# A change to a kernel

A Trainium2 kernel in raw Bass. Each change is traced through the code before it is run; then its result is given, and at the end why.

## The inputs

From the reference program:

~~~python
D_MODEL = 1024
BATCH = 1
SEQ = 512
DEPTH = 1
DEC_BATCH = 1
DEC_SEQ = 64
PAST_LEN = 512
CHUNK = 64
SB_HEAD_DIM = 64
SB_HEADS = D_MODEL // 128
SB_WIDTH = SB_HEADS * SB_HEAD_DIM
SB_QBLOCK = 128
LRU_WIDTH = D_MODEL // 2
LRU_BLOCKS = 8
LRU_BLOCK_DIM = LRU_WIDTH // LRU_BLOCKS
LRU_C = 8.0
CONV_W = 4
SSM_INNER = D_MODEL // 2
SSM_HEAD_DIM = 64
SSM_HEADS = SSM_INNER // SSM_HEAD_DIM
SSM_GROUPS = 2
SSM_HPG = SSM_HEADS // SSM_GROUPS
SSM_STATE = 128
SSM_CONV_DIM = SSM_INNER + 2 * SSM_GROUPS * SSM_STATE
MIX_WIDTH = SB_WIDTH + LRU_WIDTH + SSM_INNER
N_BRANCH = 3
IN_SPLITS = (SB_WIDTH, 2 * SB_WIDTH, 3 * SB_WIDTH,
             3 * SB_WIDTH + LRU_WIDTH, 3 * SB_WIDTH + 2 * LRU_WIDTH,
             3 * SB_WIDTH + 2 * LRU_WIDTH + SSM_INNER,
             3 * SB_WIDTH + 2 * LRU_WIDTH + SSM_INNER + SSM_CONV_DIM)
IN_PROJ_WIDTH = IN_SPLITS[-1] + SSM_HEADS
N_EXPERT_GROUPS = 4
EXPERTS_PER_GROUP = 8
N_EXPERTS = N_EXPERT_GROUPS * EXPERTS_PER_GROUP
~~~

The reference program's inputs, by name, type and shape:

~~~text
x_prompt: float32 [1, 512, 1024]
x_sample: float32 [1, 64, 1024]
cache_sb_k: float32 [1, 1, 512, 8, 64]
cache_sb_v: float32 [1, 1, 512, 8, 64]
state_lru_conv: float32 [1, 1, 3, 512]
state_lru_h: float32 [1, 1, 512]
state_ssm_conv: float32 [1, 1, 3, 1024]
state_ssm_h: float32 [1, 1, 8, 64, 128]
g_mix: float32 [1, 1024]
w_in: float32 [1, 1024, 4104]
w_gate: float32 [1, 1024, 3072]
b_gate: float32 [1, 3072]
w_branch_out: float32 [1, 1536, 1024]
w_out: float32 [1, 1024, 1024]
lru_conv_w: float32 [1, 4, 512]
lru_conv_b: float32 [1, 512]
lru_w_a: float32 [1, 8, 64, 64]
lru_b_a: float32 [1, 512]
lru_w_x: float32 [1, 8, 64, 64]
lru_b_x: float32 [1, 512]
lru_lambda: float32 [1, 512]
ssm_conv_w: float32 [1, 4, 1024]
ssm_conv_b: float32 [1, 1024]
ssm_dt_bias: float32 [1, 8]
ssm_a_log: float32 [1, 8]
ssm_d: float32 [1, 8]
ssm_norm_g: float32 [1, 512]
g_ffn: float32 [1, 1024]
w_router_group: float32 [1, 1024, 4]
b_router_group: float32 [1, 4]
w_router_expert: float32 [1, 1024, 32]
b_router_expert: float32 [1, 32]
w_expert_gate: float32 [1, 32, 1024, 512]
w_expert_up: float32 [1, 32, 1024, 512]
w_expert_down: float32 [1, 32, 512, 1024]
g_final: float32 [1024]
~~~

## The kernel

This version passes the check below. Parts that the changes do not touch are left out, as marked.

~~~python
from contextlib import ExitStack
import concourse.bass as bass
from concourse import mybir
F32 = mybir.dt.float32
F32R = mybir.dt.float32r
I32 = mybir.dt.int32
U32 = mybir.dt.uint32
ALU = mybir.AluOpType
ACT = mybir.ActivationFunctionType
AXX = mybir.AxisListType.X
P = 128
D = 1024
# ... lines 13 to 16 left out
HALF = T // 2
KD = D // P
# ... lines 19 to 21 left out
HD = 64
PAIRS = HEADS // 2
KB = SEQ // P
# ... lines 25 to 33 left out
SAMP = SEQ + GAP
# ... lines 35 to 43 left out
DE = D // 2
# ... lines 45 to 69 left out
for _b in range(3):
    for _c in range(KD):
        UNITS += [("gate", _b * D + _c * P)]
# ... lines 73 to 78 left out
UIX = {u: i for i, u in enumerate(UNITS)}
# ... lines 80 to 96 left out
for _b in range(3):
    for _c in range(KD):
        for _h in range(2):
            ITEMS += [("g", _c, _h, UIX[("gate", _b * D + _c * P)], 0, _b),
# ... lines 101 to 106 left out
for _i, _it in enumerate(ITEMS):
    IDX[(_it[0],) + _it[1:3] + _it[5:]] = _i
FIRST_OF, LAST_OF = {}, {}
for _i, _it in enumerate(ITEMS):
# ... lines 111 to 116 left out
SLOT, BEFORE, ARRIVAL = {0: 0, 1: FIRST_SLOT, 2: FIRST_SLOT + 1}, {0: None, 1: None, 2: None}, {0: 1, 1: 1, 2: 1}
# ... lines 118 to 136 left out
SPLIT_AT = {u: FIRST_OF[u] - AHEAD for u, v in enumerate(UNITS) if u > 0 and (v[0] != "branch" or v[1] > 0)}
# ... lines 138 to 141 left out
SPLIT_NO = {u: NVP + n for n, u in enumerate(SPLITS)}
# ... lines 143 to 203 left out
for _i, _s in enumerate((26, 28)):
    job(MIX1 + _s, "mix_split", 1, _i)
for _t, _s in enumerate((34, 40, 48, 56, 63)):
# ... lines 207 to 240 left out
def trunk_and_experts(nc, a, o):
    ctx = ExitStack()
    with ctx:
        def sb(name, shape, dt=F32):
            return ctx.enter_context(nc.sbuf_tensor(name, shape, dt))
        def ps(name, shape):
            return ctx.enter_context(nc.psum_tensor(name, shape, F32))
# ... lines 248 to 302 left out
        def pair_r(s, part, k):
            v = ring_r if s < NSLOT else early_r
            s %= NSLOT
            return v[:, 2 * s + part:2 * s + part + 3:2, k, :]
# ... lines 307 to 331 left out
        first = region("first", cut[0], 2 * 2048, F32)
        first_r = region("first_r", cut[0], 2 * 2048).rearrange("p (s k n) -> p s k n", s=4, k=KD)
        for s in range(2):
            raw.append(first[:, 2048 * s:2048 * s + 1024].rearrange("p (k n) -> p k n", k=KD))
# ... lines 336 to 381 left out
        w_u = at(wexp_off + 8192, 2 * KD, DE)
        w_d = at(wexp_off + 16384, 2 * (DE // P), D)
# ... lines 384 to 414 left out
        rank, first, twice, place, col, side, is_over, div = (at(take(2 * NT), NT, 2) for _ in range(8))
# ... lines 416 to 422 left out
        xT = at(take(D), KD, P)
        hidT = at(take(DE), DE // P, P)
        gate_t = at(take(DE), DE)
        hid = at(take(DE), DE)
        y_off = take(D)
        w_g = [at(wexp_off, 2 * KD, DE), at(take(2 * KD * DE), 2 * KD, DE)]
        assert cut[0] <= front
        y_high = region("y_high", y_off, D)
        y_rest = region("y_rest", g_ffn_off, D)
        over_high = region("over_high", u2_off, D)
        over_rest = region("over_rest", u2_off + D, D)
        over_hot = region("over_hot", u2T_off + D, NT * P)
        over_place = at(merged_off + D, 2 * NT, P)
        over_col, over_weight = (at(merged_off + D + 2 * NT * (P + OPAIRS * i), 2 * NT, OPAIRS) for i in range(2))
        square = [at(wexp_off + 16384 + 512 * i, 512) for i in range(2 * NT)]
        cs = [small]
        def tiny(*dims):
            n = 1
            for d in dims:
                n *= d
            cs[0] += n
            assert cs[0] <= small + SMALL
            return at(cs[0] - n, *dims)
        w_dt_h = tiny(KD * 8)
        ssq = tiny(8)
        rstd = tiny(8)
        sp_x, sp_e, sp_u, sp_l, sp_m, sp_p = (tiny(44) for _ in range(6))
        dt_sb = sp_x[:, 0:40].rearrange("p (t h) -> p t h", t=NT)
        a_exp = tiny(8)
        dA = tiny(NT, 8)
        ls4 = tiny(WT)
        ls4n = tiny(WT)
        acs = tiny(8)
        ea = tiny(8)
        cd = tiny(8)
        ssy = tiny(2)
        rsy = tiny(2)
        ss2 = tiny(8)
        rs2 = tiny(8)
        w_r = tiny(KD, 36)
        w_dt_hr = region("w_dt_high_r", small, KD * 8).rearrange("p (k n) -> p k n", k=KD)
        w_dt_rr = region("w_dt_rest_r", w_dt_off, KD * 8).rearrange("p (k n) -> p k n", k=KD)
        w_sel = tiny(NT, 2)
        ss3 = tiny(2, NT)
        rs3 = tiny(8)
        rev = tiny(NE)
        iota_f = tiny(NE)
        tok_id = tiny(NT).bitcast(I32)
        iota_i = tiny(NE).bitcast(I32)
        tok_f = tiny(NT)
        tab = tiny(NPC).bitcast(I32)
        slot_tok = tiny(NPC)
        slot_weight = tiny(NPC)
        weight_now = tiny(1)
        idx_now = tiny(1).bitcast(I32)
        over_total = tiny(1).bitcast(I32)
        over_expert = tiny(OVB).bitcast(I32)
        assert cs[0] <= small + SMALL
        pj = ps("pj", [P, 2, 512])
        za = ps("za", [P, 2, 512])
        zb = ps("zb", [P, 2, 512])
        zz = [za, zb]
        oa = ps("oa", [P, 512])
        ms = ps("ms", [P, 512])
        def add_bank(k):
            return (pj, zb)[k % NBANK // 2][:, k % 2, :]
        u2d = nc.dram_tensor("u2d", (T, D), F32, kind="Internal").ap()
        names = """
            route_ps route_in routed mix_high mix_rest vp_in consts gmix_in ut_u ut_h high_r rest_r wdt_r
            gb_zero par_in bc_in kp_in par_up ssq_r var_r std_r xn_r pe_par xt_ps ut_r pj_full pj_act pj_dve
            kp_ps kp_r ko_ps ko_r dt_ps dt_raw dt_r z_r nab_r ln_e l_r sp_r zw_r s_sum w_r_ o_r o_out
            masked conv_c silu_t silu_r turn_ps turn_r lruw_in lruw_z lru_ps lru_tr lru_ac lru_gt lru_m2
            lru_mu lru_h ob_r hs_ps hs_r td_r dec_ps acs_r d_r ea_r em_r e_r m_r xdt_r xdd_r tz_r mix_ps
            hcd_r h_r y0_r y1_r y2_r yg_r ssy_r vy_r sy_r yn_r yt_ps oc_r so_ps so_r so_out v_out tl_out
            tl_ps tl_r gm_r gains_in u2_r u2t_ps u2t_r lg_ps lg_r ids_r fexp_in fexp_r idx_r idx_seen over_c xg_in
            xt2_ps xt2_a xt2_d wu_in wd_in gate_done up_done gate_th gate_mul hid_r hidt_ps hidt_r down_a
            down_b yh_r yl_r hot_r sc_ps sc_r over_ps over_r fin_r fin_out dve_c pool_c sp_dve sp_act lru_pool side_dma""".split()
        S = {n: sem(n) for n in names}
        x_in = [sem(f"x_in{t}") for t in range(NT)]
        wg_in = [sem(f"wg_in{s}") for s in range(2)]
# ... lines 503 to 508 stand in the diff
            e, v = DRAINED[n]
            return S["pj_act"] if e == 0 else S["pj_dve"], v
        def wait_drained(eng, n):
            s, v = drained(n)
            eng.wait_ge(s, v)
        def rows(ap, lo, n):
            return ap.rearrange("l (r p) -> (l r) p", p=P)[lo:lo + n, :]
        def att_view(buf, u):
            kind, hp, kb = ATT[u]
            if kind == "p":
                return buf[:, :, 0:SEQ - kb * P]
            return buf[0:P if kb < KB else DEC, :, 0:PAIRS * DEC]
        def mix_part(br, i):
            if br == 1:
                return slice(2 * i, 2 * i + 2), slice(0, T)
            return slice(0, WT), slice(TT[i][0], TT[i][0] + TT[i][1])
        def tw_cols(t):
            o0, n = TT[t]
            lo = o0 if t < NT - 1 else SAMP
            return lo, n
        block = ctx.enter_context(nc.Block())
        @block.sync
        def _(sp):
            def reload_x(t):
                o0, n = TT[t]
                src = a["x_prompt"][0, o0:o0 + n, :] if t < NT - 1 else a["x_sample"][0]
                sp.dma_start(h[0:n, t, :], src).then_inc(x_in[t], 16)
            for t, (o0, n) in enumerate(TT):
                src = a["x_prompt"][0, o0:o0 + n, :] if t < NT - 1 else a["x_sample"][0]
                sp.dma_start(x0[0:n, t, :], src).then_inc(x_in[t], 16)
                if t == 1:
                    for c in range(2):
                        sp.dma_start(v_raw[:, :, 256 * c:256 * (c + 1)],
                                     a["w_in"][0, :, 1024 + 256 * c:1280 + 256 * c].rearrange("(k p) n -> p k n", p=P)
                                     ).then_inc(unit_in[3 * c], 16)
            for u, unit in enumerate(UNITS):
                if u == 0:
                    continue
                if u == 3:
                    sp.wait_ge(unit_in[1], 16)
                    sp.wait_ge(unit_in[2], 16)
                    sp.dma_start(kp_raw, a["cache_sb_k"][0, 0].rearrange("(b p) h d -> p b (h d)", p=P)
                                 ).then_inc(S["kp_in"], 16)
                    sp.dma_start(vp_sb, a["cache_sb_v"][0, 0].rearrange("(b p) h d -> p b (h d)", p=P)
                                 ).then_inc(S["vp_in"], 16)
                if BEFORE[u] is not None:
                    sp.wait_ge(S["pj_full"], LAST_OF[BEFORE[u]] + 1)
                if u == OUT_EARLY:
                    sp.wait_ge(S["mix_rest"], 2 + NT)
                    sp.wait_ge(S["pj_full"], MIX1 + 8 * KD)
                    sp.wait_ge(S["so_out"], 32)
                    sp.wait_ge(S["tl_out"], 16 * 6)
                if u == OUTU + 2:
                    sp.wait_ge(S["pj_full"], IDX[("g", KD - 1, 1, 2)] + 1)
                    reload_x(0)
                if unit[0] == "branch":
                    src = a["w_branch_out"][0, unit[1] * W:(unit[1] + 1) * W, 256 * unit[2]:256 * unit[2] + 256]
                    dst = (raw4 if unit[1] else ring4)[SLOT[u]]
                else:
                    w = a[{"in": "w_in", "gate": "w_gate", "out": "w_out"}[unit[0]]]
                    src = w[0, :, unit[1]:unit[1] + P]
                    dst = raw[SLOT[u]]
                sp.dma_start(dst, src.rearrange("(k p) n -> p k n", p=P)).then_inc(unit_in[SLOT[u]], 16)
            for t in range(1, NT):
# ... lines 573 to 587 stand in the diff
            sp.wait_ge(S["so_out"], 32)
            sp.wait_ge(S["tl_out"], 16 * 6)
            load("gate", None, 0, EPAIRS)
            sp.wait_ge(S["pj_full"], NITEM)
            load("up", None, 0, EPAIRS)
            load("down", None, 0, EPAIRS)
            sp.wait_ge(S["xg_in"], 16)
            load("gate", None, 1, 1 + EPAIRS, 1)
            with sp.Fori(0, EPAIRS // 2 - 1) as ii:
                for turn in range(2):
                    i = 2 * ii + turn
                    load("gate", i + 2, i + 2, i + 2 + EPAIRS, turn)
                    load("up", i + 1, i + 1, i + 1 + EPAIRS)
                    load("down", i + 1, i + 1, i + 1 + EPAIRS)
            last = EPAIRS - 1
            load("up", last, last, last + EPAIRS)
            load("down", last, last, last + EPAIRS)
            sp.wait_ge(S["routed"], 3)
            total = sp.value_load(over_total[0:1, 0:1], min_val=0, max_val=OVB)
            with ExitStack() as more:
                for j in range(OPAIRS):
                    more.enter_context(sp.If(total > j))
                    ids = [sp.value_load(over_expert[0:1, c:c + 1], min_val=0, max_val=NE - 1)
                           for c in (j, j + OPAIRS)]
                    load("gate", EPAIRS + j, *ids, turn=(EPAIRS + j) % 2)
                    load("up", EPAIRS + j, *ids)
                    load("down", EPAIRS + j, *ids)
            for t, (o0, n) in enumerate(TT):
                sp.wait_ge(S["fin_r"], t + 1)
                dst = o["y_p"][0, o0:o0 + n, :] if t < NT - 1 else o["y_s"][0]
                sp.dma_start(dst, h[0:n, t, :]).then_inc(S["fin_out"], 16)
            sp.wait_ge(S["fin_out"], 16 * NT)
            for name, n in (("v_out", 2), ("tl_out", 6), ("so_out", 2)):
                sp.wait_ge(S[name], 16 * n)
            for s in range(2):
                sp.wait_ge(ko_out[s], 16 * ((NT + 1 - s) // 2))
                sp.wait_ge(u2_out[s], 16 * ((NT + 1 - s) // 2))
        @block.tensor
        def _(pe):
            def gain_turn():
                pe.wait_ge(S["gmix_in"], 16)
                pe.transpose(ms[:, 0:KD], st_a[0:KD, :], ident[0:KD, 0:KD]).then_inc(S["pe_par"], 1)
            def params(_):
                pe.wait_ge(S["consts"], 7)
                pe.wait_ge(S["par_in"], 16 * (len(PAR_ROWS) + 2))
                pe.wait_ge(S["par_up"], 1)
                pe.transpose(ms[:, 0:NPAR], st_a[0:NPAR, :], ident[0:NPAR, 0:NPAR])
                pe.transpose(oa[:, 0:NST], st_b[0:NST, :], ident[0:NST, 0:NST]).then_inc(S["pe_par"], 1)
            def x_turn(t):
                n = TT[t][1]
                z = zz[t % 2]
                if t == 0:
                    pe.wait_ge(S["consts"], 1)
                pe.wait_ge(S["xn_r"], t + 1)
                if t >= 2:
                    pe.wait_ge(S["ut_u"], t - 1)
                for k in range(KD):
                    m = pe.transpose(z[:, k // 4, (k % 4) * P:(k % 4) * P + n], x0[0:n, t, k * P:(k + 1) * P],
                                     ident[0:n, 0:n])
                m.then_inc(S["xt_ps"], 1)
            def product(out, left, right, k, last=KD):
                pe.matmul(out, left[0], right[0], start=k == 0, stop=False)
                pe.matmul(out, left[0], right[1], start=False, stop=False)
                return pe.matmul(out, left[1], right[0], start=False, stop=k == last - 1)
            def item(n):
                it = ITEMS[n]
                kind, c, hh, u, ct = it[:5]
                if n >= 2:
                    wait_drained(pe, n - 2)
                if kind == "v":
                    pe.wait_ge(S["ut_r"], hh + 1)
                s = SLOT.get(u)
                if u in SPLIT_NO:
                    pe.wait_ge(S["rest_r"], SPLIT_NO[u + 1 if kind in "zo" else u] + 1)
                elif u is not None and kind != "v":
                    pe.wait_ge(unit_in[s], 16 * ARRIVAL[u])
                cols = slice(hh * HALF, (hh + 1) * HALF)
                bank = pj[:, n % 2, :]
                if kind == "b":
                    br = it[5]
# ... lines 668 to 685 left out
                elif kind == "v":
                    o0, rows_n = TT[hh]
                    half = slice(256 * c, 256 * (c + 1))
                    for k in range(KD):
# ... lines 690 to 692 left out
                        m = product(bank[0:rows_n, 0:256], (uh, ur), (v_high[:, k, half], v_rest[:, k, half]), k)
# ... lines 694 to 710 left out
            def past_keys(i):
                if i == 0:
                    pe.wait_ge(S["kp_in"], 16)
# ... lines 714 to 729 left out
            def dt_turn(_):
                wait_drained(pe, IDX[("dt", 0, 1)])
                pe.wait_ge(S["ko_r"], NT)
                for t, (o0, n) in enumerate(TT):
# ... lines 734 to 759 left out
            def att_after(u):
# ... lines 761 to 763 left out
                first = kb == (KB - 1 if kind == "p" else KB)
                if not first or kind == "d":
# ... lines 766 to 768 left out
                if kind == "p":
                    n = SEQ - kb * P
                    for e in range(2):
                        if not first:
# ... lines 773 to 776 left out
                else:
                    n = P if kb < KB else DEC
                    w = PAIRS * DEC
                    for e in range(2):
                        if not first:
# ... lines 782 to 786 left out
            def att_values(u):
                kind, hp, kb = ATT[u]
                w = att_a[u % 2]
                if u == 0:
                    wait_drained(pe, IDX[("v", 1, NT - 1)])
                    pe.wait_ge(S["vp_in"], 16)
# ... lines 793 to 821 left out
            def ssm_turn(t):
                lo, n = tw_cols(t)
# ... lines 824 to 829 left out
                for j in range(6):
                    z = ms if j < WT else oa
                    m = pe.transpose(z[0:n, (j % WT) * P:(j % WT + 1) * P], xconv[:, j, lo:lo + n], ident)
# ... lines 833 to 844 left out
            def ssd_decay(c):
# ... lines 846 to 859 left out
                lo, _ = tw_cols(c)
                for g in range(GROUPS):
                    m = pe.matmul(zb[0:n, 0, g * n:(g + 1) * n], xconv[:, 4 + g, lo:lo + n],
                                  xconv[:, 6 + g, lo:lo + n], start=True, stop=True)
                m.then_inc(S["dec_ps"], 1)
            def ssd_mix(c):
                o0, n = TT[c]
                lo, _ = tw_cols(c)
# ... lines 868 to 880 left out
                if c > 0:
                    state = hT if c < NT - 1 else hS
                    for g in range(GROUPS):
                        pe.matmul(oa[0:n, g * 256:(g + 1) * 256], xconv[:, 6 + g, lo:lo + n],
# ... lines 885 to 901 left out
            def state_out(i):
                pe.wait_ge(S["h_r"], NT - 1 + i)
                state = [hT, hS][i]
                for j in range(WT):
                    m = pe.transpose(ms[:, j * P:(j + 1) * P], state[:, j * P:(j + 1) * P], ident)
                m.then_inc(S["so_ps"], 1)
            def ffn_turn(t):
                o0, n = TT[t]
                z = zz[t % 2]
                pe.wait_ge(S["u2_r"], t + 1)
                if t >= 2:
                    pe.wait_ge(S["u2t_r"], t - 1)
                for k in range(KD):
                    m = pe.transpose(z[:, k // 4, (k % 4) * P:(k % 4) * P + n], u2[t % 2][0:n, k * P:(k + 1) * P],
                                     ident[0:n, 0:n])
                m.then_inc(S["u2t_ps"], 1)
            def logits(t):
                o0, n = TT[t]
                if t == 0:
                    pe.wait_ge(S["side_dma"], 32)
                    pe.wait_ge(S["so_r"], 2)
                pe.wait_ge(S["u2t_r"], t + 1)
                for k in range(KD):
                    m = pe.matmul(ms[0:n, t * 36:(t + 1) * 36], u2T[t % 2][:, k, 0:n], w_r[:, k, :],
                                  start=k == 0, stop=k == KD - 1)
                m.then_inc(S["lg_ps"], 1)
            def scatter(i, parts, behind=True):
                for k in parts:
                    q, t = divmod(k, NT)
                    o0, n = TT[t]
                    if k == 0:
                        pe.wait_ge(S["hot_r"], i + 1)
                        if behind:
                            pe.wait_ge(S["sc_r"], 2 * NT * i)
                    if k == 3:
                        pe.wait_ge(S["yl_r"], 2 * i + 2)
                    pe.wait_ge(S["yl_r"], 2 * i + q + 1)
                    if k >= NBANK:
                        pe.wait_ge(S["sc_r"], 2 * NT * i + k - NBANK + 1)
                    bank = add_bank(k)
                    half = slice(q * 512, (q + 1) * 512)
                    pe.matmul(bank[0:n, :], slot_hot[:, o0:o0 + n], y_high[:, half], start=True, stop=False)
                    pe.matmul(bank[0:n, :], slot_hot[:, o0:o0 + n], y_rest[:, half], start=False, stop=True
                              ).then_inc(S["sc_ps"], 1)
            def scatter_over(j):
                for k in range(2 * NT):
                    t, q = divmod(k, 2)
                    o0, n = TT[t]
                    if k == 0:
                        pe.wait_ge(S["hot_r"], EPAIRS + j + 1)
                    pe.wait_ge(S["yl_r"], 2 * (EPAIRS + j) + q + 1)
                    if k < 2:
                        pe.wait_ge(S["sc_r"], 2 * NT * (EPAIRS - 1))
                    else:
                        pe.wait_ge(S["over_r"], 2 * NT * j + k - 1)
                    half = slice(q * 512, (q + 1) * 512)
                    pe.matmul(pj[0:n, q, :], over_hot[:, o0:o0 + n], over_high[:, half], start=True, stop=False)
                    pe.matmul(pj[0:n, q, :], over_hot[:, o0:o0 + n], over_rest[:, half], start=False, stop=True
                              ).then_inc(S["over_ps"], 1)
                pe.wait_ge(S["over_r"], 2 * NT * (j + 1))
            def expert_pair(i, turn, before=True, over=None, first=False):
                mix = before and over is None
                pe.wait_ge(S["xg_in"], (i + 1) * 16)
                if before:
                    pe.wait_ge(S["hidt_r"], i)
                else:
                    pe.wait_ge(S["routed"], 2)
                for k in range(KD):
                    z = oa if k < KD // 2 else ms
                    m = pe.transpose(z[:, (k % 4) * P:(k % 4 + 1) * P],
                                     xg.rearrange("s (p k) -> s k p", k=KD)[:, k, :], ident)
                m.then_inc(S["xt2_ps"], 1)
                if mix:
                    scatter(i - 1, range(6), not first)
                pe.wait_ge(S["xt2_a"], i + 1)
                pe.wait_ge(S["xt2_d"], i + 1)
                par, n_turn = turn
                for b, (w, done) in enumerate(((w_g[par], "gate_done"), (w_u, "up_done"))):
                    if b == 0:
                        pe.wait_ge(wg_in[par], (n_turn + 1) * 32)
# ... lines 982 to 987 stand in the diff
                    m.then_inc(S[done], 1)
                if mix:
                    scatter(i - 1, (6, 7))
                pe.wait_ge(S["hid_r"], i + 1)
                for k in range(DE // P):
                    m = pe.transpose(oa[:, k * P:(k + 1) * P],
                                     hid.rearrange("s (p k) -> s k p", k=DE // P)[:, k, :], ident)
                m.then_inc(S["hidt_ps"], 1)
                if mix:
                    scatter(i - 1, (8, 9))
                    pe.wait_ge(S["sc_r"], 2 * NT * (i - 1) + 8)
                pe.wait_ge(S["hidt_r"], i + 1)
                pe.wait_ge(S["wd_in"], (i + 1) * 32)
                for q, done in enumerate(("down_a", "down_b")):
                    if before:
                        pe.wait_ge(S["yl_r"], 2 * i + q - 1)
                    for k in range(DE // P):
                        for j in range(2):
                            m = pe.matmul(zb[j * BLK:(j + 1) * BLK, q, :], hidT[:, k, j * BLK:(j + 1) * BLK],
                                          w_d[:, j * (DE // P) + k, q * 512:(q + 1) * 512],
                                          start=k == 0, stop=k == DE // P - 1)
                    m.then_inc(S[done], 1)
            def ranks(t):
                pe.wait_ge(S["route_in"], t + 1 if t < NT - 1 else NT + 1)
                cols = slice(t * NE, (t + 1) * NE)
                pe.matmul(oa[:, cols], u_strict, hot_sum[:, t, :], start=True, stop=False)
                m = pe.matmul(oa[:, cols], ones, tile_base[:, t, :], start=False, stop=True)
                if t == NT - 1:
                    m = pe.matmul(oa[:, NT * NE:(NT + 1) * NE], ones, tile_base[:, NT, :], start=True, stop=True)
                m.then_inc(S["route_ps"], 1)
            def table(lo, hi):
                pe.wait_ge(S["route_in"], NT if hi < NT else NT + 2)
                for c in range(2 * lo, 2 * hi):
                    m = pe.matmul(zb[:, 0, 0:EPAIRS], place_hot[:, c, :], col_hot[:, c, :], start=c == 0,
                                  stop=c == 2 * NT - 1)
                if hi == NT:
                    m.then_inc(S["route_ps"], 1)
            def weights(_):
                pe.wait_ge(S["route_in"], NT + 3)
                for c in range(2 * NT):
                    m = pe.matmul(zb[:, 1, 0:EPAIRS], place_hot[:, c, :], col_weight[:, c, :], start=c == 0,
                                  stop=c == 2 * NT - 1)
                m.then_inc(S["route_ps"], 1)
            def over_tables():
                pe.wait_ge(S["route_in"], NT + 4)
                for q, cols in enumerate((over_col, over_weight)):
                    for c in range(2 * NT):
                        m = pe.matmul(zb[:, q, 0:OPAIRS], over_place[:, c, :], cols[:, c, :], start=c == 0,
                                      stop=c == 2 * NT - 1)
                m.then_inc(S["route_ps"], 1)
            steps = {f.__name__: f for f in (past_keys, keys_out, dt_turn, att_scores, att_after, att_values,
                                             state_in, ssm_turn, lru, ssd_decay, ssd_mix, ssd_turn, tails_turn,
                                             state_out, ffn_turn, logits, ranks, table, weights, params, x_turn)}
            x_turn(0)
            gain_turn()
            x_turn(1)
            for n in range(NITEM + 1):
                for name, args in JOBS.get(n, []):
                    if name in steps:
                        steps[name](*args)
                if n < NITEM:
                    item(n)
            expert_pair(0, (0, 0), before=False)
            expert_pair(1, (1, 0), first=True)
            with pe.Fori(1, EPAIRS // 2) as ii:
                expert_pair(2 * ii, (0, ii))
                expert_pair(2 * ii + 1, (1, ii))
            pe.wait_ge(S["routed"], 3)
            total = pe.value_load(over_total[0:1, 0:1], min_val=0, max_val=OVB)
            with ExitStack() as more:
                for j in range(OPAIRS):
                    more.enter_context(pe.If(total > j))
                    if j == 0:
                        over_tables()
                    expert_pair(EPAIRS + j, ((EPAIRS + j) % 2, (EPAIRS + j) // 2), over=j)
                    scatter_over(j)
            scatter(EPAIRS - 1, range(2 * NT))
        @block.scalar
        def _(act):
            act.dma_start(st_a[0:KD, :], a["g_mix"][0].rearrange("(r p) -> r p", p=P)).then_inc(S["gmix_in"], 16)
            def x_norm(t):
                n = TT[t][1]
                act.wait_ge(x_in[t], 16)
# ... lines 1071 to 1081 left out
            def v_split(j):
                ks, half = slice(4 * (j % 2), 4 * (j % 2) + 4), slice(256 * (j // 2), 256 * (j // 2) + 256)
                act.wait_ge(unit_in[3 * (j // 2)], 16)
                act.activation(v_high[:, ks, half], v_raw[:, ks, half], ACT.Copy).then_inc(S["high_r"], 1)
# ... lines 1086 to 1107 left out
            def item(n):
# ... lines 1109 to 1114 left out
                lo = hh * HALF
                if kind == "q":
                    m = act.activation(q2[:, c, lo:lo + HALF], bank[:, 0:HALF], ACT.Copy, scale=HD ** -0.5)
# ... lines 1118 to 1127 left out
                elif kind == "dt":
                    if hh == 0:
                        act.wait_ge(S["xt_ps"], NT)
                    m = act.activation(dtT[0:8, lo:lo + HALF], bank[0:8, 0:HALF], ACT.Copy)
                elif kind in ("x", "r"):
                    j = c + (XT if kind == "r" else 0)
                    dst = xp[j % 2]
# ... lines 1135 to 1138 left out
                    if hh == 0:
                        m = act.activation(dst[:, GAP:GAP + HALF], bank[:, 0:HALF], ACT.Copy)
                    else:
                        act.activation(dst[:, GAP + HALF:GAP + SEQ], bank[:, 0:SEQ - HALF], ACT.Copy)
                        m = act.activation(dst[:, SAMP + GAP:SAMP + GAP + DEC], bank[:, SEQ - HALF:HALF], ACT.Copy)
# ... lines 1144 to 1166 left out
            def keys_out(t):
# ... lines 1168 to 1175 left out
                dst = o["k_p"][0, 0, o0:o0 + n] if t < NT - 1 else o["k_s"][0, 0]
                act.dma_start(dst.rearrange("s h d -> s (h d)"), ko[t % 2][0:n, :]).then_inc(ko_out[t % 2], 16)
# ... lines 1178 to 1267 left out
            def tails_turn(_):
# ... lines 1269 to 1272 left out
                for q, tag in enumerate("ps"):
# ... lines 1274 to 1310 left out
            def expert_pair(i, turn, before=True, over=None):
# ... lines 1312 to 1314 left out
                act.wait_ge(S["gate_done"], i + 1)
# ... lines 1316 to 1318 left out
                for q, done in enumerate(("down_a", "down_b")):
# ... lines 1320 to 1322 left out
                    half = slice(q * 512, (q + 1) * 512)
                    if over is None:
                        if before and q == 0:
                            act.wait_ge(S["sc_ps"], 2 * NT * i)
                        act.activation(y_high[:, half], zb[:, q, :], ACT.Copy, scale=weight_now
                                       ).then_inc(S["yh_r"], 1)
                    else:
# ... lines 1330 to 1334 left out
                        act.activation(over_high[:, half], zb[:, q, :], ACT.Copy, scale=weight_now
# ... lines 1336 to 1383 left out
        def bc(v, *shape):
            return v.to_broadcast(list(shape))
        @block.vector
        def _(dve):
# ... lines 1388 to 1401 left out
            def x_turn(t):
# ... lines 1403 to 1407 left out
                for b in range(2):
                    m = dve.tensor_tensor(u_rest[:, 4 * b:4 * b + 4, o0:o0 + n],
                                          z[:, b, :].rearrange("p (k l) -> p k l", k=4)[:, :, 0:n],
                                          bc(gains_mix[:, 4 * b:4 * b + 4].unsqueeze(2), P, 4, n), ALU.mult)
# ... lines 1412 to 1418 left out
            def v_split(j):
                ks, half = slice(4 * (j % 2), 4 * (j % 2) + 4), slice(256 * (j // 2), 256 * (j // 2) + 256)
                dve.wait_ge(S["high_r"], j + 1)
                dve.tensor_tensor(v_rest[:, ks, half], v_raw[:, ks, half], v_high[:, ks, half], ALU.subtract
# ... lines 1423 to 1449 left out
            def item(n):
# ... lines 1451 to 1456 left out
                lo = hh * HALF
                if kind == "k":
                    m = dve.tensor_copy(kT[:, c, lo:lo + HALF], bank[:, 0:HALF])
                elif kind == "b":
# ... lines 1461 to 1463 left out
                    dst = merged[c // 2][:, c % 2, lo:lo + HALF] if br == 0 else gtmp[k % 2]
# ... lines 1465 to 1470 left out
                    m = dve.scalar_tensor_tensor(out=dst, in0=gsb[k % 2], scalar=1.0, in1=bank[:, 0:HALF],
                                                 op0=ALU.add, op1=ALU.mult)
                elif kind == "o":
                    t, q = c, hh
                    r = TT[t][1]
                    if q == 0:
                        dve.wait_ge(x_in[t], 32)
# ... lines 1478 to 1484 left out
            def dt_turn(_):
# ... lines 1486 to 1488 left out
                link(dve.tensor_tensor(dt_sb[:, 0:4, :], ms[:, 0:32].rearrange("p (t e) -> p t e", t=4),
                                       bc(rowc[:, 0:8].unsqueeze(1), P, 4, 8), ALU.add))
# ... lines 1491 to 1510 left out
                dve.scalar_tensor_tensor(out=dA, in0=dt_sb, scalar=-1.0, in1=bc(a_exp.unsqueeze(1), P, NT, 8),
                                         op0=ALU.mult, op1=ALU.mult).then_inc(S["dt_r"], 1)
            def att_scores(u):
# ... lines 1514 to 1516 left out
                if kind == "p":
                    dve.tensor_tensor(z[:, :, 0:P], z[:, :, 0:P], bc(att_mask.unsqueeze(1), P, 2, P), ALU.add
                                      ).then_inc(S["masked"], 1)
                    dve.wait_ge(S["masked"], u + 2)
                elif kb == KB:
                    for e in range(2):
                        v = z[0:DEC, e, 0:PAIRS * DEC].rearrange("p (c q) -> p c q", c=PAIRS)
                        m = dve.tensor_tensor(v, v, bc(att_mask[0:DEC, 0:DEC].unsqueeze(1), DEC, PAIRS, DEC), ALU.add)
# ... lines 1525 to 1537 left out
            def conv(j):
# ... lines 1539 to 1547 left out
                for q, lo in enumerate((SEQ, SAMP + DEC)):
                    v = tails[:, q * 36 + base:q * 36 + base + GAP * nt].rearrange("p (k c) -> p k c", k=GAP)
                    dve.tensor_copy(v[:, :, c], src[:, lo:lo + GAP])
                dst = (xconv if ssm else xc)[:, c, :]
# ... lines 1552 to 1555 left out
                link(dve.tensor_scalar(dst, src[:, 0:TW], cpar[:, w0:w0 + 1], cpar[:, b0:b0 + 1],
                                       ALU.mult, ALU.add))
                for k in range(1, CW):
                    w = w0 + k * nt
                    m = dve.scalar_tensor_tensor(out=dst, in0=src[:, k:k + TW], scalar=cpar[:, w:w + 1], in1=dst,
# ... lines 1561 to 1582 left out
            def lru_scan(c):
# ... lines 1584 to 1590 left out
                for q, last in enumerate((SEQ - 1, SAMP + DEC - 1)):
# ... lines 1592 to 1601 left out
            def ssd_decay(c):
# ... lines 1603 to 1611 left out
                dve.tensor_tensor(e, src, bc(acs[0:n, :].unsqueeze(2), n, HEADS, n), ALU.subtract
                                  ).then_inc(S["d_r"], 1)
            def ssd_exp(c):
# ... lines 1615 to 1620 left out
                for g in range(GROUPS):
                    k = dve.tensor_tensor(mm[:, 4 * g:4 * g + 4, :], e[:, 4 * g:4 * g + 4, :],
                                          bc(zb[0:n, 0, g * n:(g + 1) * n].unsqueeze(1), n, 4, n), ALU.mult)
                k.then_inc(S["m_r"], 1)
            def ssd_mix(c):
# ... lines 1626 to 1631 left out
                if c > 0:
                    dve.wait_ge(S["yt_ps"], c)
                    link(dve.tensor_tensor(t3, oa[0:n, :].rearrange("p (e d) -> p e d", e=HEADS),
                                           bc(ea[0:n, :].unsqueeze(2), n, HEADS, HD), ALU.mult))
# ... lines 1636 to 1656 left out
            def ssd_turn(c):
# ... lines 1658 to 1660 left out
                dve.tensor_tensor(out_mix[2][:, :, o0:o0 + n], oa[:, :].rearrange("p (j l) -> p j l", j=WT)[:, :, 0:n],
                                  bc(cpar[:, g:g + 4].unsqueeze(2), P, WT, n), ALU.mult).then_inc(S["oc_r"], 1)
# ... lines 1663 to 1673 left out
            def per(v, k):
                return bc(v.unsqueeze(2), P, NT, k)
            def across(v, k=NT):
                return bc(v.unsqueeze(1), P, k, v.shape[-1])
            def one_hot(ts, dst, values, top, cand, key, keys):
                nt, k = ts.stop - ts.start, values.shape[-1]
                dst, values, cand = (v[:, ts] for v in (dst, values, cand))
                top, key = top[:, ts], key[:, ts]
                def wide(v):
                    return bc(v.unsqueeze(2), P, nt, k)
# ... lines 1684 to 1687 left out
                link(dve.tensor_tensor(dst, across(keys, nt), wide(key), ALU.is_equal))
            def pick_group(t):
# ... lines 1690 to 1706 left out
                link(dve.tensor_tensor(e_masked[:, t, :].rearrange("p (g e) -> p g e", g=NG),
                                       lg[:, t, NG:NG + NE].rearrange("p (g e) -> p g e", g=NG),
                                       bc(g_cand[:, t, :].unsqueeze(2), P, NG, EPG), ALU.add))
# ... lines 1710 to 1728 left out
            def place_tile(t):
                dve.wait_ge(S["route_ps"], t + 1)
                link(dve.tensor_tensor(picked[:, :, t, :], both_hot[:, :, t, :],
                                       bc(oa[:, t * NE:(t + 1) * NE].unsqueeze(1), P, 2, NE), ALU.mult))
# ... lines 1733 to 1739 left out
            def hots(lo, hi):
                cs, k = slice(2 * lo, 2 * hi), 2 * (hi - lo)
                if lo == 0:
# ... lines 1743 to 1745 left out
                dve.tensor_tensor(place_hot[:, cs], bc(iota_pf.unsqueeze(1), P, k, P),
                                  bc(flat(place)[:, cs].unsqueeze(2), P, k, P), ALU.is_equal)
                link(dve.tensor_tensor(col_hot[:, cs], bc(even.unsqueeze(1), P, k, EPAIRS),
                                       bc(flat(col)[:, cs].unsqueeze(2), P, k, EPAIRS), ALU.is_equal))
                c4 = col_hot.rearrange("p (t s) c -> p t (s c)", s=2)[:, lo:hi]
                dve.tensor_tensor(c4, c4, bc(tok_f[:, lo:hi].unsqueeze(2), P, hi - lo, 2 * EPAIRS), ALU.mult
# ... lines 1752 to 1761 left out
            def weights(_):
# ... lines 1763 to 1769 left out
                link(dve.tensor_tensor(col_weight, bc(even.unsqueeze(1), P, 2 * NT, EPAIRS),
                                       bc(flat(col).unsqueeze(2), P, 2 * NT, EPAIRS), ALU.is_equal))
                dve.memset(w_sel[DEC:P, NT - 1, :], 0.0)
                link(dve.memset(slot_weight, 0.0))
                dve.tensor_tensor(col_weight, col_weight, bc(flat(w_sel).unsqueeze(2), P, 2 * NT, EPAIRS), ALU.mult
# ... lines 1775 to 1778 left out
            def floor_div(dst, src, d, then=link):
                then(dve.tensor_scalar(dst, src, 1.0 / d, 0.5 / d - 0.5, ALU.mult, ALU.add))
                then(dve.tensor_scalar(dst, dst, ROUND, None, ALU.add))
                then(dve.tensor_scalar(dst, dst, ROUND, None, ALU.subtract))
            def over_counts():
# ... lines 1784 to 1787 left out
                link(dve.tensor_tensor(over_cmp, bc(over_incl.unsqueeze(1), P, OVB, NE),
                                       bc(iota_f[:, 0:OVB].unsqueeze(2), P, OVB, NE), ALU.is_le))
# ... lines 1790 to 1797 left out
            def over_tables():
                step(dve.tensor_tensor(picked, both_hot, bc(over_start.unsqueeze(1).unsqueeze(1), P, 2, NT, NE),
                                       ALU.mult))
                step(dve.tensor_reduce(first.rearrange("p t s -> p s t"), picked, AXX, ALU.add))
# ... lines 1802 to 1805 left out
                step(dve.scalar_tensor_tensor(out=first, in0=first, scalar=-1.0, in1=div, op0=ALU.add, op1=ALU.add))
                step(dve.tensor_scalar(side, first, float(OPAIRS), None, ALU.is_ge))
                step(dve.scalar_tensor_tensor(out=first, in0=side, scalar=-float(OPAIRS), in1=first,
                                              op0=ALU.mult, op1=ALU.add))
                step(dve.scalar_tensor_tensor(out=col, in0=first, scalar=1.0, in1=is_over, op0=ALU.add, op1=ALU.mult))
# ... lines 1811 to 1814 left out
                dve.tensor_tensor(over_place, bc(iota_pf.unsqueeze(1), P, k2, P),
                                  bc(flat(place).unsqueeze(2), P, k2, P), ALU.is_equal)
                for dst in (over_col, over_weight):
                    m = dve.tensor_tensor(dst, bc(iota_f[:, 0:OPAIRS].unsqueeze(1), P, k2, OPAIRS),
                                          bc(flat(col).unsqueeze(2), P, k2, OPAIRS), ALU.is_equal)
                step(m)
                c4 = over_col.rearrange("p (t s) c -> p t (s c)", s=2)
                dve.tensor_tensor(c4, c4, bc(tok_f.unsqueeze(2), P, NT, 2 * OPAIRS), ALU.mult)
                dve.tensor_tensor(over_weight, over_weight, bc(flat(w_sel).unsqueeze(2), P, k2, OPAIRS), ALU.mult
# ... lines 1824 to 1849 left out
            def expert_pair(i, turn, before=True, over=None, first=False):
                mix = before and over is None
                behind = not first
# ... lines 1853 to 1863 left out
                dve.wait_ge(S["up_done"], i + 1)
# ... lines 1865 to 1868 left out
                if over is None:
                    dve.tensor_scalar(slot_hot, tok_no, slot_tok[:, bass.ds(i, 1)], None, ALU.is_equal)
                    dve.tensor_copy(weight_now, slot_weight[:, bass.ds(i, 1)]).then_inc(S["hot_r"], 1)
                    for q in range(2):
                        half = slice(q * 512, (q + 1) * 512)
                        dve.wait_ge(S["yh_r"], 2 * i + q + 1)
                        dve.scalar_tensor_tensor(out=y_rest[:, half], in0=zb[:, q, :],
                                                 scalar=weight_now, in1=y_high[:, half],
                                                 op0=ALU.mult, op1=ALU.subtract).then_inc(S["yl_r"], 1)
                else:
                    dve.tensor_scalar(over_hot, tok_no, slot_tok[:, i:i + 1], None, ALU.is_equal)
                    dve.tensor_copy(weight_now, slot_weight[:, i:i + 1]).then_inc(S["hot_r"], 1)
                    for q in range(2):
                        half = slice(q * 512, (q + 1) * 512)
                        dve.wait_ge(S["yh_r"], 2 * i + q + 1)
                        dve.scalar_tensor_tensor(out=over_rest[:, half], in0=zb[:, q, :],
                                                 scalar=weight_now, in1=over_high[:, half],
# ... lines 1886 to 1919 left out
            expert_pair(1, (1, 0), first=True)
# ... lines 1921 to 1940 left out
        def _(pool):
# ... lines 1942 to 1944 left out
            def mask(dst, src, op, fill, step, ch):
                pool.affine_select(out=dst, in_=src, pattern=[[step, P]], compare_op=op, fill=fill, base=0,
                                   channel_multiplier=ch).then_inc(S["consts"], 1)
            mask(ident, zeros, ALU.not_equal, 1.0, -1, 1)
            lo = 0
            for name, k in PAR_ROWS:
                if name == "g_mix":
                    lo += k
                    continue
                src = a[name][0]
                if len(src.shape) == 1:
                    src = src.rearrange("(r p) -> r p", p=P)
                elif len(src.shape) == 2:
                    src = src.rearrange("k (r p) -> (k r) p", p=P)
                pool.dma_start(st_a[lo:lo + k, :], src).then_inc(S["par_in"], 16)
                lo += k
# ... lines 1961 to 1964 left out
            for lo, n, name in ((0, 8, "ssm_dt_bias"), (8, 8, "ssm_a_log"), (16, 8, "ssm_d"),
                                (24, 4, "b_router_group"), (28, 32, "b_router_expert")):
                pool.dma_start(rowc[:, lo:lo + n], a[name][0:1, :].partition_broadcast(P)
# ... lines 1968 to 1984 left out
            for lo, k, name in ((0, NG, "w_router_group"), (NG, NE, "w_router_expert")):
                pool.dma_start(w_r[:, :, lo:lo + k], a[name][0].rearrange("(k p) n -> p k n", p=P)
# ... lines 1987 to 2013 left out
            def lru_weights():
# ... lines 2015 to 2019 left out
                for g, name in enumerate(("lru_w_a", "lru_w_x")):
                    blocks = a[name][0].rearrange("(c q) i j -> q i c j", q=2)
                    for q in range(2):
                        half = slice(q * HD, (q + 1) * HD)
                        pool.dma_start(lru_w[half, g, :, half], blocks[q]).then_inc(S["lruw_in"], 16)
# ... lines 2025 to 2040 left out
            def decays(c):
# ... lines 2042 to 2046 left out
                pool.tensor_tensor(td, bc(u_incl[0:n, 0:n].unsqueeze(1), n, HEADS, n),
                                   bc(dA[0:n, c, :].unsqueeze(2), n, HEADS, n), ALU.mult).then_inc(S["td_r"], 1)
            def ssd_decay(c):
# ... lines 2050 to 2054 left out
                pool.tensor_tensor(e, e, bc(ssd_mask[0:n, 0:n].unsqueeze(1), n, HEADS, n), ALU.add
# ... lines 2056 to 2061 left out
                pool.tensor_tensor(xdt[0:n], xs3, bc(dt_sb[0:n, c, :].unsqueeze(2), n, HEADS, HD), ALU.mult
# ... lines 2063 to 2070 left out
            def ssd_mix(c):
# ... lines 2072 to 2074 left out
                if c > 0:
                    pool.wait_ge(S["ea_r"], c + 1)
                    s3 = state.rearrange("p (e d) -> p e d", e=HEADS)
                    pool.tensor_tensor(s3, s3, bc(cd.unsqueeze(2), P, HEADS, HD), ALU.mult).then_inc(S["hcd_r"], 1)
                xs3 = xs_tok[0:n, c, :].rearrange("p (e d) -> p e d", e=HEADS)
                pool.tensor_tensor(xs3, xs3, bc(rowc[0:n, 16:24].unsqueeze(2), n, HEADS, HD), ALU.mult
# ... lines 2081 to 2121 left out
            def expert_pair(i, turn, before=True):
# ... lines 2123 to 2153 left out
def kernel(**inputs):
# ... lines 2155 to 2159 left out
    for name, x in inputs.items():
        arrays["in_" + name] = np.ascontiguousarray(x)
        a[name] = nc.dram_tensor("in_" + name, arrays["in_" + name].shape, F32, kind="ExternalInput").ap()
    for name, shape in OUTS:
        o[name] = nc.dram_tensor("out_" + name, shape, F32, kind="ExternalOutput").ap()
# ... lines 2165 to 2167 left out
~~~

## The check

Each version is built for the chip and then run in the instruction-level simulator with its race detector on. The run must end, and the outputs must be finite and agree with the reference within bounds. A version can fail by a data race, a semaphore race, a deadlock, NaN or inf, wrong values, a read of memory that it has not written, or a refusal by the build. The simulator fills memory that was never written with NaN and refuses most reads of bytes that still belong to an earlier tile.

## Change 1, to the kernel above

~~~diff
--- before.py
+++ after.py
@@ -503,6 +503,8 @@
         ko_out = [sem(f"ko_out{s}") for s in range(2)]
         u2_out = [sem(f"u2_out{s}") for s in range(2)]
         unit_in = [sem(f"unit_in{s}") for s in range(NSLOT)]
+        wg_more, wu_more = x_in[0:2], x_in[2]
+        MORE = 32
         unit_in += [sem("out_in")] * NSLOT
         unit_in += unit_in[1:3]
         def drained(n):
@@ -573,15 +575,20 @@
                 reload_x(t)
             def load(kind, i, first, second, turn=0):
                 name, dst, used, before, arrived = {
-                    "gate": ("w_expert_gate", w_g[turn], "gate_done", 2, wg_in[turn]),
-                    "up": ("w_expert_up", w_u, "up_done", 1, S["wu_in"]),
-                    "down": ("w_expert_down", w_d, "down_b", 1, S["wd_in"])}[kind]
+                    "gate": ("w_expert_gate", w_g[turn], "gate_done", 2, (wg_in[turn], wg_more[turn])),
+                    "up": ("w_expert_up", w_u, "up_done", 1, (S["wu_in"], wu_more)),
+                    "down": ("w_expert_down", w_d, "down_b", 1, (S["wd_in"],))}[kind]
                 if i is not None:
                     sp.wait_ge(S[used], i - before + 1)
                 k = (DE if kind == "down" else D) // P
-                for j, w in enumerate((first, second)):
-                    half = dst[:, k * j:k * (j + 1), :].rearrange("p k f -> p (k f)").unsqueeze(1)
-                    sp.dma_start(half, expert_w(name, w)).then_inc(arrived, 16)
+                kp = k // len(arrived)
+                for part, landed in enumerate(arrived):
+                    for j, w in enumerate((first, second)):
+                        lo = k * j + kp * part
+                        piece = dst[:, lo:lo + kp, :]
+                        n = piece.shape[1] * piece.shape[2]
+                        sp.dma_start(piece.rearrange("p k f -> p (k f)").unsqueeze(1),
+                                     expert_w(name, w)[:, :, n * part:n * (part + 1)]).then_inc(landed, 16)
             def expert_w(name, e):
                 return a[name][0].rearrange("e (p k) f -> p e (k f)", p=P)[:, bass.ds(e, 1), :]
             sp.wait_ge(S["gm_r"], 4 * KD)
@@ -982,6 +989,11 @@
                     else:
                         pe.wait_ge(S["wu_in"], (i + 1) * 32)
                     for k in range(KD):
+                        if k == KD // 2:
+                            if b == 0:
+                                pe.wait_ge(wg_more[par], (n_turn + 1) * 32 + MORE)
+                            else:
+                                pe.wait_ge(wu_more, (i + 1) * 32 + MORE)
                         for j in range(2):
                             m = pe.matmul(za[j * BLK:(j + 1) * BLK, b, :], xT[:, k, j * BLK:(j + 1) * BLK],
                                           w[:, j * KD + k, :], start=k == 0, stop=k == KD - 1)
~~~

### Trace

1. Hunks in order.
 - Names: `wg_more` is an alias of `x_in[0]` and `x_in[1]`, `wu_more` is an alias of `x_in[2]`, and `MORE = 32`. No new semaphore is created.
 - `load`: gate and up are cut into two k-parts. Part 0 signals the old semaphore (`wg_in[turn]` or `wu_in`) and part 1 signals the alias. Down stays in one part.
 - PE `expert_pair`: at `k == KD // 2` a second wait is added on `x_in[par]` or `x_in[2]`, before the matmuls into `za[:, b, :]`.

2. Do the pieces cover the buffer? For gate, `k` = 1024/128 = 8, there are two parts and `kp` = 4. With j=0, part 0 writes rows 0..3 and part 1 writes 4..7. With j=1 they are 8..11 and 12..15. `piece` is [128, 4, 512], so `n` = 2048, and the source slice `[:, :, 2048*part:2048*(part+1)]` of a row of 4096 matches. The destination becomes [128, 1, 2048], the same shape as the source. For down, `k` = 4, `kp` = 4 and `n` = 4096, which is the old transfer. Coverage is exact.

3. Does PE read only landed rows? The matmul reads `w[:, j * KD + k, :]`. For k = 0..3 these are rows 0..3 and 8..11, which are part 0. `wg_in[par] >= (n_turn + 1) * 32` counts both part-0 transfers of 16. For k = 4..7 the rows belong to part 1, behind the new wait. The accumulation group gets only a wait between two matmuls, so `start` and `stop` are unchanged.

4. Do the constants agree with the totals? `x_in[t]` gets 16 from the first load and 16 from `reload_x(t)`, hence 32.
 - Gate pair 0: 32 + 32 = 64, and the wait is `(0 + 1) * 32 + 32` = 64.
 - Gate pair 1 (`n_turn` 0, par 1): `x_in[1]` reaches 64, and the wait is 64.
 - Gate pair 2 (`n_turn` 1, par 0): 96 against 96. It is issued only after `gate_done >= 1`, which follows pair 0's wait.
 - Up pair i: `x_in[2]` = 32 + 32(i+1). Each next up load waits `up_done >= i`.
 - The overflow pairs carry the same count, with `n_turn = (EPAIRS + j) // 2`.
 No PE wait is unreachable, so no deadlock arises from the counts.

5. Overwriting: part-1 writes keep the old `sp.wait_ge(S[used], i - before + 1)` ahead of both parts. `gate_done` and `up_done` hang on the last matmul, k = 7, so both halves have been read by then. That closes the write-after-read side.

6. Who else waits on the borrowed semaphores? Printed: `act.wait_ge(x_in[t], 16)` in `x_norm`, and on DVE, in the "o" items, `if q == 0: dve.wait_ge(x_in[t], 32)`. The first is met long before any expert load. The second means that the reloaded x tile is in `h`. Expert increments must not be able to arrive before that DVE wait has passed. Each alias needs an order from SP's issue back to it.

7. `x_in[2]`, used by up: SP runs `sp.wait_ge(S["pj_full"], NITEM)` before `load("up", None, ...)`. PE `item(n)` runs `wait_drained(pe, n - 2)`, so all items but the last two have been drained by then. The tile-2 item with q == 0 has later "o" items behind it in either natural ordering of tiles and columns, so its DVE wait has passed. Ordered.

8. `x_in[1]`, used by odd gates: `load("gate", None, 1, ...)` comes after `sp.wait_ge(S["xg_in"], 16)`, the gather of routed tokens. That follows routing, which depends on every "o" result. Ordered.

9. `x_in[0]`, used by even gates: `load("gate", None, 0, EPAIRS)` is issued before the `NITEM` wait. Ahead of it stand `gm_r >= 4 * KD`, `so_out >= 32` and `tl_out >= 96`. The last two were already awaited at `OUT_EARLY`. The `gm_r` increments are left out; the count 4*KD equals two per (c, half) of the gate items, which fits the merging of branches that the out-projection consumes. No printed line before the load shows SP waiting for DVE's "o" item of tile 0, nor for `x_in[0]` itself. `BEFORE` for the out units is left out; the printed waits around them are on gate items and on `gm_r`, which would be redundant if SP had already waited for "o" items.

10. Follow the values. Before `reload_x(0)`, `x_in[0]` is 16. SP issues that reload after the last gate item's `pj_full`, then the rest of the out weights and reloads 1..4, then the gate pieces. Nothing makes SP wait for the reload to land. The two part-1 pieces add up to 32 to `x_in[0]`. DVE's `x_in[0] >= 32` can therefore be met by some engines' increments from the reload plus some from the gate pieces, or by the gate pieces alone.

11. Does queue order on SP close this? The Trainium skill's DMA page says completion is not FIFO per issuing engine, and that two DMAs in flight sharing one semaphore can let a wait pass before the earlier one has landed. So no. Before the change, the gate load touched only `wg_in[0]`, and `x_in[0]` ended at 32 with the reload, so DVE's wait was unambiguous.

12. In a run the reload probably lands first, since several transfers are issued after it. Values would then still be right, and `h` would be read correctly. What remains is an increment of `x_in[0]` unordered with DVE's wait on the same semaphore, which is a semaphore race. The possible early read of `h` is its consequence.

13. Weighing: the slices, totals and overwrite order hold, and `x_in[1]` and `x_in[2]` are separated from their old waiters by `xg_in` and by `pj_full >= NITEM`. The even gate buffer's alias is not, on the printed lines: pair 0's gate load runs ahead of the out-projection items that still wait on `x_in[0] >= 32`. The forecast is a semaphore race there, with the unseen `gm_r` and `BEFORE` lines as the main doubt.

Verdict before the run: it fails with a semaphore race (chance of passing: 23 in 100).

### Result

The version failed with a semaphore race.

~~~text
SemaphoreRace: DVE (I-9624) waits for semaphore $237 x_in0 >= 32, which can be met by SP (I-239) (incremented it to 32) and also by SP (I-253) (incremented it to 64): on hardware the wait may pass after either.
~~~

## Trying a fix

Steps 9 and 10 found this fault. I-239, which brings `x_in0` to 32, fits `reload_x(0)`; I-253, at 64, fits pair 0's part-1 gate piece. SP must see `x_in[0] >= 32` before that gate load; step 7 and 8's orders cover the other two aliases.

~~~diff
--- before.py
+++ after.py
@@ -595,4 +595,5 @@
             sp.wait_ge(S["so_out"], 32)
             sp.wait_ge(S["tl_out"], 16 * 6)
+            sp.wait_ge(wg_more[0], 32)
             load("gate", None, 0, EPAIRS)
             sp.wait_ge(S["pj_full"], NITEM)
~~~

The gate increments now follow both increments that DVE's wait for 32 counts, so they need no order after the wait itself. SP issues both x loads of tile 0 earlier, so the new wait can be met without any later work, and PE's totals of 64 and 96 stay. The remaining risk is a race on `x_in[1]` or `x_in[2]` hidden by the first report, since the order of the "o" items is left out. Chance of passing: 88 in 100.

The patched version passed the check.

The run confirms that the wait on `wg_more[0]` removes the race, and no other fault showed; it was not run on a chip. The patch cures the fault and keeps the split loads. Both halves of pair 0's gate load, and SP's later loads, now wait for `reload_x(0)` to land. Of the two halves only the second needs that, so the sentence that SP must see `x_in[0] >= 32` before that gate load is too strict: a wait ahead of part 1 alone, or an order of part 1 after DVE's own wait, would also meet the rule. Neither was run.

## Why change 1 failed

The rule is that a wait for at least a count is safe from an increment it did not count when that increment is ordered after the wait, or after the increments the wait counted. The gate pieces were ordered after neither. The Trainium skill's DMA page makes it a chip hazard too: with two DMAs in flight on one semaphore, a wait can pass before the earlier has landed. DVE could then use a stale `h` (likely; the reading line is left out).

The trace in hindsight. The forecast was right. Steps 9 to 11 decided it. Step 6 asks too much: expert increments need not come after DVE's wait if they come after the increments that it counts, and the patched version rests on that second order. Step 12 leaves out the same order when it calls an increment unordered with DVE's wait a semaphore race: in the patched version the gate increments are still not ordered after that wait, and there is no race. Step 4's "Each next up load waits `up_done >= i`" is loose: the load of pair i waits for i, the one after it for i + 1; the conclusion stands. Step 9 rested on left-out `BEFORE` and `gm_r` lines; the message settles that no such order protected the wait. Step 7 assumed an unseen item order, and step 12's landing order was a guess that fits the totals. The first message named only `x_in0`; the patched version, which leaves the other two aliases as they were, passed, so the check found no race on them.

To carry over. When a change adds increments to an existing semaphore, list every wait on it that does not count them, and find what orders them after that wait or after the increments that the wait counts. Matching totals do not supply that order.
